# A change to a kernel

A Trainium2 kernel in Tile for eight cores. Each change is traced through the code before it is run; then its result is given, and at the end why.

## The inputs

From the reference program:

~~~python
D_MODEL = 1024
BATCH = 1
SEQ = 512
DEPTH = 1
HEAD_DIM = 64
NSA_HEADS = D_MODEL // 2 // HEAD_DIM
NSA_KV_GROUPS = 2
CMP_BLOCK = 32
CMP_STRIDE = 16
CMP_HIDDEN = 256
SEL_BLOCK = 64
SEL_TOPN = 16
NSA_WINDOW = 512
SWA_HEADS = D_MODEL // 2 // HEAD_DIM
SWA_KV_HEADS = 2
SWA_WINDOW = 128
REL_BUCKETS = 32
REL_MAX_DIST = 128
MEM_LEN = 256
XATTN_HEADS = 4
XATTN_HEAD_DIM = D_MODEL // XATTN_HEADS
D_FF = ((8 * D_MODEL // 3 + 127) // 128) * 128
NSA_WIDTH = NSA_HEADS * HEAD_DIM
NSA_KV_WIDTH = NSA_KV_GROUPS * HEAD_DIM
SWA_WIDTH = SWA_HEADS * HEAD_DIM
SWA_KV_WIDTH = SWA_KV_HEADS * HEAD_DIM
IN_WIDTH = NSA_WIDTH + 6 * NSA_KV_WIDTH + 3 * NSA_HEADS + SWA_WIDTH + 2 * SWA_KV_WIDTH + 2 * D_MODEL
Q_BLOCK = 128
EPS = 1e-6
NEG_INF = -1e30
FORCE = 1e4
kernel_name = 'hybrid_nsa_swa_sink_macaron_layer'
~~~

The reference program's inputs, by name, type and shape, before any split over the cores:

~~~text
x: bfloat16 [1, 512, 1024]
mem: bfloat16 [1, 256, 1024]
norm_ffn1: bfloat16 [1, 1024]
w1_gate: bfloat16 [1, 1024, 2816]
w1_up: bfloat16 [1, 1024, 2816]
w1_down: bfloat16 [1, 2816, 1024]
norm_mix: bfloat16 [1, 1024]
w_in: bfloat16 [1, 1024, 4120]
cmp_pe_k: bfloat16 [1, 32, 64]
cmp_w1_k: bfloat16 [1, 2048, 256]
cmp_w2_k: bfloat16 [1, 256, 64]
cmp_pe_v: bfloat16 [1, 32, 64]
cmp_w1_v: bfloat16 [1, 2048, 256]
cmp_w2_v: bfloat16 [1, 256, 64]
attn_sinks: bfloat16 [1, 8]
rel_bias: bfloat16 [32, 16]
w_up_a: bfloat16 [1, 512, 1024]
w_up_b: bfloat16 [1, 512, 1024]
w_out: bfloat16 [1, 1024, 1024]
norm_xattn: bfloat16 [1, 1024]
norm_mem: bfloat16 [1, 1024]
w_xq: bfloat16 [1, 1024, 1024]
w_xkv: bfloat16 [1, 1024, 2048]
w_xo: bfloat16 [1, 1024, 1024]
norm_ffn2: bfloat16 [1, 1024]
w2_gate: bfloat16 [1, 1024, 2816]
w2_up: bfloat16 [1, 1024, 2816]
w2_down: bfloat16 [1, 2816, 1024]
norm_final: bfloat16 [1024]
~~~

## The kernel

This version passes the check below. Parts that the changes do not touch are left out, as marked.

~~~python
import math
from contextlib import ExitStack
import numpy as np
import ml_dtypes
import concourse.bass as bass
from concourse import mybir
BF = mybir.dt.bfloat16
F32 = mybir.dt.float32
H = mybir.dt.float16
ACT = mybir.ActivationFunctionType
ALU = mybir.AluOpType
AX = mybir.AxisListType
GROUPS = [list(range(8))]
ALL = ("core_a", "core_b", "hbm")
D = 1024
EPS = 1e-6
NEG = -1e30
TABW = 1024
# ... lines 19 to 62 left out
def kernel(tc, ins, outs):
    nc = tc.nc
    V, A, PE, G, SP = nc.vector, nc.scalar, nc.tensor, nc.gpsimd, nc.sync
# ... lines 66 to 69 left out
    W = {k: v[0] for k, v in ins.items() if len(v.shape) == 3}
    pid = nc.sync.partition_id()
    pidg = nc.gpsimd.partition_id()
    with ExitStack() as es:
        es.enter_context(tc.manual_schedule())
        sb = es.enter_context(tc.sbuf_pool(name="sb", bufs=1))
        wk = es.enter_context(tc.sbuf_pool(name="wk", bufs=2))
# ... lines 77 to 79 left out
        def S(name, shape, dt=BF, tag=None, bufs=1):
            return sb.tile(shape, dt, name=name, tag=tag or name, bufs=bufs)
        def PS(shape, dt=F32):
            return pp.tile(shape, dt, name="ps", tag="ps")
        def PT(shape, dt=BF):
            return pt.tile(shape, dt, name="pst", tag="pst")
        def preload(f):
            A.preload_act_table(f)
        def fmaj(k):
            return W[k].rearrange("(k p) n -> p k n", p=128)
# ... lines 90 to 94 left out
        A.dma_start(out=rows1[:], in_=ins["norm_ffn1"][0].rearrange("(k p) -> k p", p=128))
        A.dma_start(out=cst[:, 0:128], in_=cst_d[:, 0:128])
        ident, idrev, rep, sel = cst[:, 0:128], cst[:, 128:256], cst[0:64, 256:512], cst[:, 512:536]
        def ffn_w(i, tag):
            t = S(f"wf{i}", [128, 8704], tag=tag)
            return (t[:, 0:2816].rearrange("p (k n) -> p k n", k=8), t[:, 2816:5632].rearrange("p (k n) -> p k n", k=8),
                    t[:, 5632:8704].rearrange("p (k n) -> p k n", k=3))
        def gu_load(i, wg, wu, h):
            for wt, k in ((wg, f"w{i}_gate"), (wu, f"w{i}_up")):
                SP.dma_start(out=wt[:, 4 * h:4 * h + 4, :], in_=fmaj(k)[:, 4 * h:4 * h + 4, :])
# ... lines 105 to 107 left out
        w1g, w1u, w1d = ffn_w(1, "w1")
# ... lines 109 to 114 left out
        G.dma_start(out=cst[:, 128:536], in_=cst_d[:, 128:536])
        rows = S("rows", [44, 128])
        for n, k in enumerate(["norm_mem", "norm_mix", "norm_xattn", "norm_ffn2", "norm_final"]):
            src = ins[k] if k == "norm_final" else ins[k][0]
# ... lines 119 to 121 left out
        relaug = S("relaug", [33, 16])
        V.memset(relaug[:], 1.0)
        G.dma_start(out=relaug[0:32, :], in_=ins["rel_bias"][:, :])
        relp = S("relp", [33, 16])
        sink_bf = S("sinkbf", [128, 2])
# ... lines 127 to 131 left out
        SP.dma_start(out=xo_own[:], in_=x.rearrange("(a i s) d -> s i a d", a=2, s=8)[bass.ds(pid, 1)].squeeze(0))
        onehot = S("onehot", [33, 2 * TABW], tag="wxq")
        SP.dma_start(out=onehot[:], in_=one_d[bass.ds(pid, 1), :, :].squeeze(0))
        cval = S("cval", [128, 2])
        SP.dma_start(out=cval[:], in_=cv_d[bass.ds(pid, 1), :, :].squeeze(0))
        mema = S("mema", [128, 2, D], tag="xa0")
        memt = [mema[:, t, :] for t in range(2)]
        SP.dma_start(out=mema[:], in_=ins["mem"][0].rearrange("(t p) d -> p t d", p=128))
        win = fmaj("w_in")
        wAB = S("wAB", [128, 8, 1280], tag="r1")
        wC = S("wC", [128, 8, 792])
        wkv = S("wkv", [128, 8, 2, 128])
        SP.dma_start(out=wAB[:, :, 512:1280], in_=win[:, :, 512:1280])
        SP.dma_start(out=wC[:, :, 536:792], in_=win[:, :, 1816:2072])
        wGs = S("wGs", [128, 8, 2, 128])
# ... lines 147 to 153 stand in the diff
        def fence(ap):
            SP.dma_start(out=(fence_d if ap.dtype == BF else fence_h)[0:1, 8 * nf[0]:8 * nf[0] + 8], in_=ap)
            nf[0] += 1
        ones = S("ones", [128, 128])
        V.memset(ones[:], 1.0)
        onesh = S("onesh", [128, 128], H)
        V.memset(onesh[:], 1.0)
        epst = S("epst", [128, 1], F32)
        V.memset(epst[:], EPS)
        epss = S("epss", [128, 2], F32)
        V.memset(epss[:, 0:1], EPS / 256)
        V.memset(epss[:, 1:2], EPS / 4096)
# ... lines 166 to 170 left out
        sinkf = S("sinkf", [128, 2], F32)
        nsink = S("nsink", [128, 2], F32)
        kcS = S("kcS", [128, 2, 2, 64], H)
# ... lines 174 to 182 left out
        def gcol(n):
            return gF[:, {3: 0, 1: 8, 2: 16, 4: 24, 5: 32}[n]:][:, 0:8]
        def sumsq(tiles, ss, t0):
            for t, xx in enumerate(tiles):
                junk = S(f"jk{nf[0]}{t0}{t}", [128, D], tag=f"jk{t % 2}")
                if t % 2 == 0:
                    A.activation(junk[:], xx, ACT.Square, accum_out=ss[:, t0 + t:t0 + t + 1])
                else:
                    V.scalar_tensor_tensor(junk[:], xx, 1.0, xx, ALU.mult, ALU.mult, accum_out=ss[:, t0 + t:t0 + t + 1])
        def rdiag(ss, n, nt):
            rt = S(f"rt{n}", [128, nt], F32)
            A.activation(rt[:], ss[:], ACT.Sqrt, bias=epst[:], scale=1.0 / D)
            rr = S(f"rr{n}", [128, nt], F32)
            V.reciprocal(rr[:], rt[:])
            dg = [wk.tile([128, 128], H, name=f"dg{t}", tag=f"dg{t}", bufs=1) for t in range(nt)]
            for t in range(nt):
                V.tensor_scalar(dg[t][:], ident, rr[:, t:t + 1], None, ALU.mult)
            return dg
# ... lines 201 to 219 left out
        def gate_up(wg, wu, mov, ms, hooks=()):
            pg = {m: PS([128, 2, 256]) for m in ms}
            for k in range(8):
                if k >= 2 and k - 2 < len(hooks):
                    hooks[k - 2]()
                for m in ms:
                    for j, wt in enumerate((wg, wu)):
                        PE.matmul(pg[m][:sizes[m], j, :], wt[:, k, 128 * m:128 * m + sizes[m]], mov(k),
                                  start=(k == 0 and j == 0), stop=(k == 7), skip_group_check=True)
            return pg
        def silu(a, pg, ms, rb=None):
            zts, sgs = {}, {}
            for m in ms:
                z = sizes[m]
                sgs[m] = wk.tile([128, 256], H, name="sg", tag="sg", bufs=3)
                gate = pg[m][:z, 0, :]
                if rb is not None:
                    zts[m] = wk.tile([128, 2, 256], H, name="zt", tag="zt", bufs=3)
                    V.tensor_tensor(zts[m][:z].rearrange("p j (r i) -> p j r i", r=8), pg[m][:z].rearrange("p j (r i) -> p j r i", r=8),
                                    rb[:z].unsqueeze(1).to_broadcast([z, 2, 8, 32]), ALU.mult)
                    gate = zts[m][:z, 0, :]
                A.activation(sgs[m][:z], gate, ACT.Silu)
            for m in ms:
                z = sizes[m]
                up = pg[m][:z, 1, :] if rb is None else zts[m][:z, 1, :]
                V.scalar_tensor_tensor(act[a][:z, m, :], up, 0.5 / FS, sgs[m][:z], ALU.mult, ALU.mult)
# ... lines 246 to 253 left out
        def down_out(part, pss):
            for n, ps in enumerate(pss):
                dst = part[:, :, 2 * n:2 * n + 2, :].rearrange("p s f i -> p f s i")
                src = ps[:].rearrange("p f (s i) -> p f s i", s=8)
                if n % 2 == 0:
                    A.copy(dst, src)
                else:
                    V.tensor_copy(dst, src)
        def a2a(cc, recv, part, n):
            return cc.remote_dma_broadcast_einops(recv, part[:].rearrange("p s f i -> p s (f i)"),
                                                  remote_sem=cc.sems[n], rearrange="R p S f -> S p R f")
        def new_act(i):
# ... lines 266 to 299 stand in the diff
                ps = PS([128, 4, 32])
                flat = ps[:].rearrange("p f i -> p (f i)")
                if first is not None:
                    for f4 in range(4):
                        ft = 4 * p + f4
                        PE.matmul(ps[:, f4, :], first[:, 128 * ft:128 * ft + 128], ident[0:32, 0:32],
                                  start=(f4 == 0), stop=False, skip_group_check=True)
                else:
                    PE.matmul(ps[:], idh[:], res[:, 4 * p:4 * p + 4, :], start=True, stop=False, skip_group_check=True)
                out.append(ps)
            for p in range(2):
# ... lines 311 to 314 left out
        tab = S("tab", [8, 2, TABW], tag="wxo")
# ... lines 316 to 318 left out
        bias_t = S("bias", [128, 2, 2, 512])
        bias = [[bias_t[:, g, w, :] for g in range(2)] for w in range(2)]
        ss3 = S("ss3", [128, 2], F32)
        def mid_consts():
            gps = PT([128, 44])
            PE.transpose(gps[:], rows[:], ident[0:44, 0:44])
            V.tensor_copy(idh[:], ident)
            V.tensor_scalar(id32[:], ident, FS, None, ALU.mult)
            V.tensor_copy(gT[:], gps[:])
            V.tensor_copy(gF[:, 0:8], gps[:, 0:8])
            V.tensor_scalar(gF[:, 8:16], gps[:, 8:16], 1.0 / 16, None, ALU.mult)
            V.tensor_scalar(gF[:, 16:24], gps[:, 16:24], 1.0 / 32, None, ALU.mult)
            V.tensor_scalar(gF[:, 24:32], gps[:, 24:32], 1.0 / 16, None, ALU.mult)
# ... lines 332 to 354 stand in the diff
            sumsq([xa[a][:, t, :] for t in range(2)], ss0, 2 * a)
# ... lines 356 to 361 stand in the diff
            for t in range(4):
                PE.matmul(psr[:, t, :], onesh[:], dgs[t][:], start=True, stop=True, skip_group_check=True)
            for a in range(2):
                V.tensor_copy(rrb[:, a, :].rearrange("p (r t q) -> p t q r", r=4, t=2),
                              psr[:, 2 * a:2 * a + 2, :].rearrange("p t (q r) -> p t q r", r=4))
        dgs = []
        mov1 = [lambda k, a=a: hT[a][:, k, :] for a in range(2)]
        stats(0)
        pg0 = gate_up(w1g, w1u, mov1[0], (0, 1, 2), [lambda: None, lambda: (xpose(1), stats0())] + [lambda: None] * 3 + [spread0])
        silu(0, pg0, (0, 1, 2), rrb[:, 0, :].rearrange("p (r i) -> p r i", r=8))
        pg1 = gate_up(w1g, w1u, mov1[1], (0,))
        silu(1, pg1, (0,), rrb[:, 1, :].rearrange("p (r i) -> p r i", r=8))
        rv = [[S(f"recv1{a}{p}", [128, 8, 128], H, tag=f"rv{a}{p}") for p in range(2)] for a in range(2)]
        ka = S("ka", [128, 2, 8, 160], H)
        va = [S(f"va{a}", [128, 3, 2, 128], H) for a in range(2)]
        h2 = S("h2", [128, 2, 8, 32], H, tag="hh", bufs=2)
        x1h = S("x1h", [128, 8, 64], H)
        kmg = S("kmg", [128, 8, 128], H)
        cols = [(wAB, 512), (wAB, 640), (wAB, 768), (wAB, 1024), (wC, 536)]
        big = S("big", [128, 7168], H, tag="w2")
        hB = big[:, 0:4096].rearrange("p (a r f) -> p a r f", a=2, r=8)
        cB = big[:, 4096:6144].rearrange("p (r f) -> p r f", r=8)
        gall = big[:, 6144:7168].rearrange("p (r f) -> p r f", r=8)
        if True:
            es_c = ExitStack()
            cc = es_c.enter_context(tc.collective(replica_groups=GROUPS, shared_outs=[rv[0][0][:], rv[0][1][:], rv[1][0][:], rv[1][1][:], ka[:], va[0][:], va[1][:], big[:]], sems=12))
            inc = [None] * 12
            AI = {(0, 0): 0, (1, 0): 1, (0, 1): 10, (1, 1): 11}
            def down(a, wd, part, p):
                pss = down_mm(a, wd, [4 * p + f for f in range(4)])
                down_out(part[a][p], pss)
                n = AI[a, p]
                inc[n] = a2a(cc, rv[a][p][:], part[a][p], n)
            def get(a):
                for p in range(2):
                    cc.wait_inc(cc.sems[AI[a, p]], inc[AI[a, p]], acquire=[rv[a][p][:]])
            down(0, w1d, part, 0)
# ... lines 399 to 414 stand in the diff
                ps = rsum(rv[a], xo_own[:, a, :])
                sq = wk.tile([128, 8, 32], BF, name="sq", tag="sq", bufs=1)
                for p in range(2):
                    sl = slice(4 * p, 4 * p + 4)
                    V.tensor_tensor(hr[a][p][:], ps[p][:], gcol(1)[:, sl].unsqueeze(2).to_broadcast([128, 4, 32]), ALU.mult)
                    A.activation(sq[:, sl, :], ps[p][:], ACT.Square)
                return ps, sq
            def kproj(a, sq, nxt=None):
                psk = PS([128, 5, 32])
                for k0 in (0, 4):
                    for j, (wt, c0) in enumerate(cols):
                        for k in range(k0, k0 + 4):
                            PE.matmul(psk[:, j, :], wt[:, k, c0:c0 + 128], hr[a][k // 4][:, k % 4, :], start=(k == 0 and j == 0), stop=(k == 7),
                                      skip_group_check=True)
                    if k0 == 0:
                        psn = PT([128, 32], F32)
                        for k in range(8):
                            PE.matmul(psn[:], ones[:], sq[:, k, :], start=(k == 0), stop=(k == 7))
                rt = wk.tile([128, 32], F32, name="frt", tag="frt")
                A.activation(rt[:], psn[:], ACT.Sqrt, bias=epss[:, 0:1], scale=1.0 / (256 * D))
                if nxt is not None:
                    preload(nxt)
                rr = wk.tile([128, 32], F32, name="frr", tag="frr")
                V.reciprocal(rr[:], rt[:])
                kown = wk.tile([128, 160], H, name="kown", tag="kown")
                V.tensor_tensor(kown[:].rearrange("p (j i) -> p j i", j=5), psk[:], rr[:].unsqueeze(1).to_broadcast([128, 5, 32]), ALU.mult)
                inc[2 + 2 * a] = cc.remote_dma_broadcast_einops(ka[:, a], kown[:], remote_sem=cc.sems[2 + 2 * a], repeat="R p f -> S p R f")
                for p in range(2):
                    V.tensor_tensor(h2[:, a, 4 * p:4 * p + 4, :], hr[a][p][:], rr[:].unsqueeze(1).to_broadcast([128, 4, 32]), ALU.mult)
            def vproj(a):
                psv = PS([96, 128])
                for k in range(8):
                    for j, (wt, c0) in enumerate([(wAB, 896), (wAB, 1152), (wC, 664)]):
                        PE.matmul(psv[32 * j:32 * j + 32, :], h2[:, a, k, :], wt[:, k, c0:c0 + 128], start=(k == 0), stop=(k == 7),
                                  skip_group_check=True)
                vown = wk.tile([96, 128], H, name="vown", tag="vown")
                A.copy(vown[:], psv[:])
# ... lines 452 to 468 stand in the diff
                for t in range(2):
                    PE.matmul(ps[:, 128 * t:128 * t + 128], memt[t][:, 128 * ft:128 * ft + 128], dg3[t][:], start=True, stop=True)
                if ft % 2:
# ... lines 472 to 544 stand in the diff
            out = [PS([128, 4, 64]) for _ in range(2)]
            if res is not None:
                for p in range(2):
                    PE.matmul(out[p][:].rearrange("p f i -> p (f i)"), idh[:], res[:, 4 * p:4 * p + 4, :].rearrange("p f i -> p (f i)"),
                              start=True, stop=False, skip_group_check=True)
            for p, kh in order:
                if 4 * kh >= kk:
                    continue
                for f in range(4):
                    for k in range(4 * kh, 4 * kh + 4):
                        PE.matmul(out[p][:, f, :], wt[:, k, 512 * p + 128 * f:512 * p + 128 * f + 128], src[:, k, :],
                                  start=(res is None and k == 0 and f == 0), stop=(k == kk - 1), skip_group_check=True)
                if done is not None and 4 * kh + 4 == kk:
                    done(p, out[p])
            return out
        oTa = S("oTa", [128, 4, 64], H)
        oTb = S("oTb", [128, 4, 64], H)
        kcT = S("kcT", [128, 31], H)
        vc = S("vc", [31, 2, 64], H)
# ... lines 564 to 569 stand in the diff
                if i0 < i1:
                    yield 256 * h + 8 * i0 - k0, 8 * (i1 - i0), ka[64 * g:64 * g + 64, h, :, 32 * j + i0:32 * j + i1].rearrange("p r i -> p i r")
        def stage1(u):
            br, half, g = u
            hg = 2 * half + g
            q, kj, k0 = (qb, 4, KB0[half]) if br == 3 else (qa, 1 + br, 0)
            n = NK[half] - k0
            ps = PS([128, 512])
            PE.matmul(ps[:, :n], idrev, bias[br == 3][g][:, 512 - n:512], start=True, stop=False, skip_group_check=True)
            for o, w, kv in kview(g, kj, k0, NK[half]):
                PE.matmul(ps[:, o:o + w], q[64 * g:64 * g + 64, half].rearrange("p m i -> p (m i)"), kv, start=False, stop=True,
                          skip_group_check=True)
            nm = NMT[:, hg, br:br + 1]
# ... lines 583 to 589 stand in the diff
            nb = (n + 127) // 128
            w = min(n, 128)
            tp = PT([128, 4, 128], H)
            for b in range(nb):
                PE.transpose(tp[:w, b, :], P[:, 128 * b:128 * b + w], idh[:])
            pT = wk.tile([128, 4, 128], H, name="pT", tag="pT", bufs=3)
            if u[0] == 3:
                A.copy(pT[:w, :nb, :], tp[:w, :nb, :])
            else:
                V.tensor_copy(pT[:w, :nb, :], tp[:w, :nb, :])
            return pT, nb
        def stage3(u, pT, nb, oo):
            br, half, g = u
            for b in range(nb):
# ... lines 604 to 606 left out
                else:
                    kb = KB0[half] // 128 if br == 3 else 0
                    PE.matmul(oo, pT[:, b, :], va[(kb + b) // 2][:, br - 1, (kb + b) % 2, 64 * g:64 * g + 64], start=(b == 0), stop=(b == nb - 1),
                              skip_group_check=True)
# ... lines 611 to 615 left out
        P_ = {}
        def s1(u):
            P_[u] = stage1(u)
        def tr(u):
            P_[u] = stage2(u, *P_[u])
        def ov(u):
            stage3(u, *P_[u], seg(u[1], u[0], u[2]))
        def seg(half, br, g):
            return oo[1 - half if br == 3 else half][:, 2 * br - 2 + g, :]
        o16s = [wk.tile([128, 64], H, name="o16", tag="o16", bufs=4) for _ in range(4)]
        es_o = [wk.tile([128, 2], F32, name="es_o", tag="es_o", bufs=2) for _ in range(2)]
        def swa(half):
            hs = slice(2 * half, 2 * half + 2)
            es_in = wk.tile([128, 2], F32, name="es_in", tag="es_in")
            V.tensor_tensor(es_in[:], NMT[:, hs, 3], sinkf[:], ALU.add)
            A.activation(es_o[half][:], es_in[:], ACT.Exp)
        def swa_out(half):
            hs = slice(2 * half, 2 * half + 2)
            V.tensor_tensor(SCT[:, hs, 3], DEN[:, hs, 3], es_o[half][:], ALU.add)
# ... lines 635 to 664 stand in the diff
            for ht in range(2):
                for m in range(2):
# ... lines 667 to 712 stand in the diff
            PE.matmul(psh[:].rearrange("p a n -> p (a n)"), idh[:], cB[:, r, :], start=(r == 0), stop=(r == 7))
        s1((1, 1, 1))
        tr((3, 1, 1))
        ov((3, 1, 0))
        swa(1)
        pbias = S("pbias", [128, 4], F32)
        V.tensor_copy(pbias[:], psh[:, :, 62])
        hx = S("hx", [128, 4, 62], F32, tag="jk0")
        V.tensor_tensor(hx[:], psh[:, :, 0:62], pbias[:].unsqueeze(2).to_broadcast([128, 4, 62]), ALU.add)
        hu = S("hu", [128, 4, 62], F32, tag="jk1")
        s1((2, 1, 0))
        V.scalar_tensor_tensor(hu[:], hx[:], 0.044715, hx[:], ALU.mult, ALU.mult)
        V.scalar_tensor_tensor(hu[:], hu[:], 1.0, hx[:], ALU.add, ALU.mult)
        tr((1, 1, 0))
        hth = S("hth", [128, 4, 62], F32, tag="xown")
# ... lines 728 to 734 stand in the diff
        tr((1, 1, 1))
        ov((1, 1, 0))
        psc = PS([128, 31])
        for g in range(2):
            for ht in range(2):
                PE.matmul(psc[64 * g:64 * g + 64, :], cw2[:, 0, ht, :], hid[:, ht, g, :], start=(ht == 0), stop=(ht == 1))
        A.activation(kcT[:], psc[:], ACT.Copy, scale=0.5)
        psw = PS([31, 2, 64])
        for g in range(2):
            for ht in range(2):
                PE.matmul(psw[:, g, :], hid[:, 2 + ht, g, :], cw2[:, 1, ht, :], start=(ht == 0), stop=(ht == 1))
        A.activation(vc[:], psw[:], ACT.Copy, scale=0.5)
        gate_part(1, 1)
        inc[9] = cc.remote_dma_broadcast_einops(gall, gsh[:], remote_sem=cc.sems[9], rearrange="R p S f -> S p R f")
        cc.wait_inc(cc.sems[9], inc[9], acquire=[gall])
        es_c.close()
        with tc.collective(replica_groups=GROUPS, shared_outs=[mkv[:]], sems=1) as cc:
            i2 = cc.remote_dma_broadcast_einops(mkv[:], kvo[:], remote_sem=cc.sems[0], repeat="R p f -> S p R f")
            cc.wait_inc(cc.sems[0], i2, acquire=[mkv[:]])
# ... lines 754 to 804 left out
        for half in range(2):
            for g in range(2):
                PE.matmul(ooC[:, 2 * half + g, :], pTC[:CN[half], 2 * half + g, :], vc[:CN[half], g, :], start=True, stop=True,
                          skip_group_check=True)
# ... lines 809 to 821 left out
        for p in range(2):
            sl = slice(4 * p, 4 * p + 4)
# ... lines 824 to 826 left out
        for p in range(2):
            sl = slice(4 * p, 4 * p + 4)
# ... lines 829 to 833 left out
        sq2 = wk.tile([128, 8, 64], BF, name="sq", tag="sq", bufs=1)
        def out2(p, ps):
            sl = slice(4 * p, 4 * p + 4)
# ... lines 837 to 839 left out
        psq = lin(wxq, 8, xg2)
# ... lines 841 to 897 left out
        sq4 = wk.tile([128, 8, 64], BF, name="sq", tag="sq", bufs=1)
        def out3(p, ps):
            sl = slice(4 * p, 4 * p + 4)
# ... lines 901 to 905 left out
        with tc.collective(replica_groups=GROUPS, shared_outs=[hAt[:], rrA[:]], sems=3) as cc:
            incs = []
            def out3x(p, ps):
                out3(p, ps)
                incs.append(cc.remote_dma_broadcast_einops(hA[p], xg4[p][:].rearrange("p f i -> p (f i)"),
                                                           remote_sem=cc.sems[p], repeat="R p f -> S p R f"))
# ... lines 912 to 915 left out
            rt4 = wk.tile([128, 64], F32, name="frt", tag="frt")
# ... lines 917 to 920 left out
            ir = cc.remote_dma_broadcast_einops(rrA[:], rr4[:], remote_sem=cc.sems[2], repeat="R p f -> S p R f")
# ... lines 922 to 924 left out
            for p in range(2):
                cc.wait_inc(cc.sems[p], incs[p], acquire=[hA[p]])
            fence(hA[0][0:1, 7, 0:8])
            down_load(2, w2d)
            cc.wait_inc(cc.sems[2], ir, acquire=[rrA[:]])
# ... lines 930 to 936 left out
        ov = outs[0][0].rearrange("(a i r) d -> a i r d", a=2, r=8)
# ... lines 938 to 941 left out
        with tc.collective(replica_groups=GROUPS, shared_outs=[rv2[0][0][:], rv2[0][1][:], rv2[1][0][:], rv2[1][1][:], yat[0][:], yat[1][:]], sems=8) as cc:
# ... lines 943 to 948 left out
            def get2(a):
                for p in range(2):
                    n, i = inc2[a, p]
                    cc.wait_inc(cc.sems[n], i, acquire=[rv2[a][p][:]])
            def tail1(a):
                ps = rsum(rv2[a], None, x3h[:, :, 32 * a:32 * a + 32])
                sq = wk.tile([128, 8, 32], BF, name="sq", tag="sq", bufs=1)
# ... lines 956 to 974 left out
            def gather(a):
                iy = []
                for p in range(2):
                    n = (2, 3, 6, 7)[2 * a + p]
                    iy.append((n, cc.remote_dma_broadcast_einops(yat[a][:, p], yt[a][p], remote_sem=cc.sems[n], repeat="R p f -> S p R f")))
                for p in range(2):
                    cc.wait_inc(cc.sems[iy[p][0]], iy[p][1], acquire=[yat[a][:, p]])
# ... lines 982 to 1003 left out
~~~

## The check

Each version is built for the chip and then run in the instruction-level simulator with its race detector on. The run must end, and the outputs must be finite and agree with the reference within bounds. A version can fail by a data race, a semaphore race, a deadlock, NaN or inf, wrong values, a read of memory that it has not written, or a refusal by the build. The simulator fills memory that was never written with NaN and refuses most reads of bytes that still belong to an earlier tile. Tile gives a tile its slot at its first write; tiles of one tag take their slots in the order in which the code first writes them, while other ready work may be reordered; a deadlock over slots is found when the kernel is built. The race detector takes semaphore waits and drains, with what follows from them, as order. Queue order serves between TensorE's matmuls and transposes, except in the row-tile case below; on another engine it does not order a compute instruction's write after an earlier compute instruction's read, whatever the distance. It also counts as data races, when nothing orders them, two engines on one PSUM bank and 32-partition quadrant, reads included; two matmuls from different row tiles of one tiling mode into one bank and quadrant; and two Pool instructions in which different Q7 cores both read or both write the same 16 partitions, the cores being counted from each operand's start partition. A wait on an engine's compute instruction covers its earlier compute instructions. Most reads of SBUF or PSUM bytes last written under another tensor's name are refused, padding included.

## Change 1, to the kernel above

~~~diff
--- before.py
+++ after.py
@@ -147,7 +147,7 @@
         def wgs_load(j):
             SP.dma_start(out=wGs[:, :, j, :],
                          in_=W["w_in"][:, 2072 + D * j:2072 + D * j + D].rearrange("(k p) (c n) -> c p k n", p=128, c=8)[bass.ds(pid, 1)].squeeze(0))
-        wgs_load(0)
+        SP.dma_start(out=wAB[:, 0:4, 0:512], in_=win[:, 0:4, 0:512])
         fence_d = dr.tile([1, 256], BF, name="fence_d")
         fence_h = dr.tile([1, 256], H, name="fence_h")
         nf = [0]
@@ -266,34 +266,6 @@
             for a in range(2):
                 act[a] = S(f"act{i}{a}", [128, 3, 256], H, tag=f"act{a}")
             return [[S(f"part{i}_{a}{p}", [128, 8, 4, 32], H, tag=f"part{a}{p}") for p in range(2)] for a in range(2)]
-        class norm:
-            def __init__(self, n, xs, Wd):
-                self.Wd = Wd
-                gc = gcol(n)
-                sq = wk.tile([128, 8, Wd], BF, name="sq", tag="sq", bufs=1)
-                self.xg = wk.tile([128, 8, Wd], F32, name="xg", tag="xg", bufs=1)
-                self.sq = sq
-                for p in range(2):
-                    A.activation(sq[:, 4 * p:4 * p + 4, :], xs[p], ACT.Square)
-                for p in (1, 0):
-                    sl = slice(4 * p, 4 * p + 4)
-                    V.tensor_tensor(self.xg[:, sl, :], xs[p], gc[:, sl].unsqueeze(2).to_broadcast([128, 4, Wd]), ALU.mult)
-            def mm(self):
-                self.ps = PS([128, self.Wd])
-                for k in range(8):
-                    PE.matmul(self.ps[:], ones[:], self.sq[:, k, :], start=(k == 0), stop=(k == 7))
-            def post(self, nxt, dsts):
-                rt = wk.tile([128, self.Wd], F32, name="frt", tag="frt")
-                A.activation(rt[:], self.ps[:], ACT.Sqrt, bias=epst[:], scale=1.0 / D)
-                if nxt is not None:
-                    preload(nxt)
-                rr = wk.tile([128, self.Wd], F32, name="frr", tag="frr")
-                V.reciprocal(rr[:], rt[:])
-                for dst, fs, ts in dsts:
-                    nf_, nt_ = fs.stop - fs.start, ts.stop - ts.start
-                    V.tensor_tensor(dst, self.xg[:, fs, ts], rr[:, ts].unsqueeze(1).to_broadcast([128, nf_, nt_]), ALU.mult)
-        def halves(t):
-            return [t[:, 0:4, :], t[:, 4:8, :]]
         def rsum(recv, first=None, res=None):
             out = []
             for p in range(2):
@@ -332,23 +304,24 @@
             V.tensor_scalar(gF[:, 32:40], gps[:, 32:40], 1.0 / 64, None, ALU.mult)
             V.tensor_copy(kcS[:, :, :, 62], gT[:, 40:44].rearrange("p (j m) -> p j m", j=2))
             V.memset(kcS[:, :, :, 63], 0.0)
-            V.tensor_copy(sinkf[:], sink_bf[:])
-            V.tensor_copy(relp[:].rearrange("p (w h g) -> p w h g", w=2, h=4), relaug[:].rearrange("p (w g h) -> p w h g", w=2, g=2))
-            V.tensor_scalar(nsink[:], sinkf[:], -1.0, None, ALU.mult)
         def mid_tab(w, hh):
             ps = PT([8, 512], F32)
             PE.matmul(ps[:], relp[:, 8 * w:8 * w + 8],
                       onehot[:, w * TABW + 512 * hh:w * TABW + 512 * hh + 512], start=True, stop=True)
-            V.tensor_copy(tab[:, w, 512 * hh:512 * hh + 512], ps[:])
+            A.copy(tab[:, w, 512 * hh:512 * hh + 512], ps[:])
         def bias_load():
             SP.dma_start(out=tabd[:], in_=tab[:])
-            SP.dma_start(out=wC[:, 0:4, 0:536], in_=win[:, 0:4, 1280:1816])
+            SP.dma_start(out=wC[:, 4:8, 0:536], in_=win[:, 4:8, 1280:1816])
             tap = tabd[:]
             for hd in range(4):
                 SP.dma_start(out=bias_t[32 * hd:32 * hd + 32].rearrange("p g w n -> p (g w) n"),
                              in_=bass.AP(tap.tensor, tap.offset + hd * 4 * TABW, [[8, 32], [TABW, 4], [1, 512]]))
         xpose(0)
         warm(6)
+        def sink_consts():
+            V.tensor_copy(sinkf[:], sink_bf[:])
+            V.tensor_copy(relp[:].rearrange("p (w h g) -> p w h g", w=2, h=4), relaug[:].rearrange("p (w g h) -> p w h g", w=2, g=2))
+            V.tensor_scalar(nsink[:], sinkf[:], -1.0, None, ALU.mult)
         part = new_act(1)
         rrb = S("rrb", [128, 2, 256], F32, tag="kmg")
         def stats(a):
@@ -356,6 +329,7 @@
         def stats0():
             stats(1)
             dgs.extend(rdiag(ss0, 0, 4))
+            sink_consts()
             preload(ACT.Silu)
         def spread0():
             psr = PT([128, 4, 128], F32)
@@ -399,16 +373,11 @@
             down(0, w1d, part, 1)
             get(0)
             fence(rv[0][1][0:1, 7, 0:8])
-            for j in range(2):
-                SP.dma_start(out=wkv[:, :, j, :],
-                             in_=W["w_xkv"].rearrange("(k p) (j c n) -> c p k j n", p=128, j=2, c=8)[bass.ds(pid, 1), :, :, j, :].squeeze(0))
-            wgs_load(1)
+            SP.dma_start(out=wAB[:, 4:8, 0:512], in_=win[:, 4:8, 0:512])
+            SP.dma_start(out=wC[:, 0:4, 0:536], in_=win[:, 0:4, 1280:1816])
+            sumsq(memt, ss3, 0)
             pg1 = gate_up(w1g, w1u, mov1[1], (1,), [mid_consts, lambda: mid_tab(0, 0), lambda: mid_tab(0, 1)])
             silu(1, pg1, (1,), rrb[:, 1, :].rearrange("p (r i) -> p r i", r=8))
-            sumsq(memt, ss3, 0)
-            pg1 = gate_up(w1g, w1u, mov1[1], (2,), [lambda: mid_tab(1, 0), lambda: mid_tab(1, 1)])
-            silu(1, pg1, (2,), rrb[:, 1, :].rearrange("p (r i) -> p r i", r=8))
-            bias_load()
             preload(ACT.Sqrt)
             hr = [[S(f"hr{a}{p}", [128, 4, 32], H) for p in range(2)] for a in range(2)]
             def kvraw(a):
@@ -452,17 +421,31 @@
                 inc[3 + 2 * a] = cc.remote_dma_broadcast_einops(va[a][:].rearrange("p t b c -> p (t b) c"), vown[:],
                                                                 remote_sem=cc.sems[3 + 2 * a],
                                                                 repeat="R (x i) c -> S (i R) x c", sizes={"i": 16, "x": 6})
+            def hb_send(a):
+                inc[6 + a] = cc.remote_dma_broadcast_einops(hB[:, a], h2[:, a].rearrange("p f i -> p (f i)"), remote_sem=cc.sems[6 + a],
+                                                            repeat="R p f -> S p R f")
             def keep(a, ps):
                 for p in range(2):
                     A.activation(x1h[:, 4 * p:4 * p + 4, 32 * a:32 * a + 32], ps[p][:], ACT.Copy, scale=2.0)
             ps1, sq1 = kvraw(0)
+            dg3 = []
+            def stats3():
+                dg3.extend(rdiag(ss3, 3, 2))
+                preload(ACT.Silu)
+            pg1 = gate_up(w1g, w1u, mov1[1], (2,), [lambda: mid_tab(1, 0), lambda: mid_tab(1, 1), lambda: kproj(0, sq1), stats3])
+            silu(1, pg1, (2,), rrb[:, 1, :].rearrange("p (r i) -> p r i", r=8))
+            bias_load()
+            vproj(0)
+            keep(0, ps1)
             down(1, w1d, part, 0)
-            kproj(0, sq1)
             down(1, w1d, part, 1)
-            keep(0, ps1)
+            preload(ACT.Sqrt)
             get(1)
-            dg3 = rdiag(ss3, 3, 2)
-            vproj(0)
+            hb_send(0)
+            fence(rv[1][1][0:1, 7, 0:8])
+            for j in range(2):
+                SP.dma_start(out=wkv[:, :, j, :],
+                             in_=W["w_xkv"].rearrange("(k p) (j c n) -> c p k j n", p=128, j=2, c=8)[bass.ds(pid, 1), :, :, j, :].squeeze(0))
             memT = S("memT", [128, 8, 256], H)
             for ft in range(8):
                 ps = PS([128, 256])
@@ -472,73 +455,20 @@
                     A.activation(memT[:, ft, :], ps[:], ACT.Copy, scale=gcol(3)[:, ft:ft + 1])
                 else:
                     V.tensor_scalar(memT[:, ft, :], ps[:], gcol(3)[:, ft:ft + 1], None, ALU.mult)
-            fence(rv[1][1][0:1, 7, 0:8])
-            SP.dma_start(out=wC[:, 4:8, 0:536], in_=win[:, 4:8, 1280:1816])
-            for hh in range(2):
-                SP.dma_start(out=wAB[:, 4 * hh:4 * hh + 4, 0:512], in_=win[:, 4 * hh:4 * hh + 4, 0:512])
             kvo = S("kvo", [128, 512], H)
-            ps1, sq1 = kvraw(1)
-            psm = PS([128, 2, 256])
-            for k in range(8):
-                PE.matmul(psm[:, 0, :], wkv[:, k, 0, :], memT[:, k, :], start=(k == 0), stop=(k == 7))
-            kproj(1, sq1, ACT.Exp)
-            for t in range(2):
-                for k in range(8):
-                    PE.matmul(psm[:, 1, 128 * t:128 * t + 128], memT[:, k, 128 * t:128 * t + 128], wkv[:, k, 1, :], start=(k == 0), stop=(k == 7))
-            vproj(1)
-            keep(1, ps1)
-            A.copy(kvo[:], psm[:].rearrange("p a n -> p (a n)"))
             for a in (0,):
                 cc.wait_inc(cc.sems[2 + 2 * a], inc[2 + 2 * a], acquire=[ka[:, a]])
                 cc.wait_inc(cc.sems[3 + 2 * a], inc[3 + 2 * a], acquire=[va[a][:]])
-            V.tensor_copy(kmg[:].rearrange("p r (j i) -> p r j i", j=2)[:, :, :, 0:32], ka[:, 0, :, 0:64].rearrange("p r (j i) -> p r j i", j=2))
-            for a in range(2):
-                inc[6 + a] = cc.remote_dma_broadcast_einops(hB[:, a], h2[:, a].rearrange("p f i -> p (f i)"), remote_sem=cc.sems[6 + a],
-                                                            repeat="R p f -> S p R f")
-            cc.wait_inc(cc.sems[4], inc[4], acquire=[ka[:, 1]])
-            cc.wait_inc(cc.sems[5], inc[5], acquire=[va[1][:]])
         qa = S("qa", [128, 2, 4, 32], H)
         qb = S("qb", [128, 2, 4, 32], H)
-        def qproj(q, wt, c0):
-            psq = PS([128, 4, 64])
+        def qproj(q, wt, c0, a):
+            psq = PS([128, 4, 32])
             for m in range(4):
                 for g in range(2):
                     for k in range(8):
-                        PE.matmul(psq[64 * g:64 * g + 64, m, :], wt[:, k, c0 + 256 * g + 64 * m:c0 + 256 * g + 64 * m + 64], h2[:, :, k, :],
+                        PE.matmul(psq[64 * g:64 * g + 64, m, :], wt[:, k, c0 + 256 * g + 64 * m:c0 + 256 * g + 64 * m + 64], h2[:, a, k, :],
                                   start=(k == 0), stop=(k == 7))
-            V.tensor_scalar(q[:], psq[:].rearrange("p m (a i) -> p a m i", a=2), 0.125, None, ALU.mult)
-        cw1 = S("cw1", [128, 2, 2, 256], tag="xa1")
-        cw2 = S("cw2", [128, 2, 2, 64])
-        for j, k in enumerate("kv"):
-            SP.dma_start(out=cw1[:, j], in_=W[f"cmp_w1_{k}"].rearrange("(m p) n -> p m n", p=128))
-            SP.dma_start(out=cw2[:, j], in_=W[f"cmp_w2_{k}"].rearrange("(m p) n -> p m n", p=128))
-        fence(ka[0:1, 1, 7, 0:8])
-        late = []
-        def pace(dst, src, probe):
-            SP.dma_start(out=dst, in_=src)
-            late.append(probe)
-            if len(late) >= 2:
-                fence(late[-2])
-        wup = S("wup", [128, 2, 4, D], tag="r1")
-        for j, k in ((1, "w_up_b"), (0, "w_up_a")):
-            for hh in range(2):
-                pace(wup[:, j, 2 * hh:2 * hh + 2], fmaj(k)[:, 2 * hh:2 * hh + 2], wup[0:1, j, 2 * hh:2 * hh + 1, 0:8])
-        wout = S("wout", [128, 8, D], tag="w1")
-        wxq = S("wxq", [128, 8, D])
-        wxo = S("wxo", [128, 8, D])
-        rowsl = [(wt, k, i) for wt, k in ((wout, "w_out"), (wxq, "w_xq"), (wxo, "w_xo")) for i in range(8)]
-        for n in range(0, 24, 3):
-            grp = rowsl[n:n + 3]
-            while grp:
-                wt, k, i = grp[0]
-                c = sum(1 for e in grp if e[1] == k)
-                SP.dma_start(out=wt[:, i:i + c, :], in_=fmaj(k)[:, i:i + c, :])
-                grp = grp[c:]
-            late.append(wt[0:1, i:i + 1, 0:8])
-            fence(late[-2])
-        w2g, w2u, w2d = ffn_w(2, "w2")
-        for hh in range(2):
-            gu_load(2, w2g, w2u, hh)
+            V.tensor_scalar(q[:, a], psq[:], 0.125, None, ALU.mult)
         KM = [(0, 0), (1, 0), (0, 1), (1, 1)]
         MK = [(0, 0), (0, 1), (1, 0), (1, 1)]
         def lin(wt, kk, src, order=KM, res=None, done=None):
@@ -564,6 +494,26 @@
         NMT = S("nmt", [128, 4, 4], F32)
         DEN = S("dent", [128, 4, 4], F32)
         SCT = S("sct", [128, 4, 4], F32)
+        PX = {}
+        def s1a(brs):
+            for g in range(2):
+                ps = PS([128, 2, 256])
+                for n, br in enumerate(brs):
+                    q, kj = (qb, 4) if br == 3 else (qa, 1 + br)
+                    PE.matmul(ps[:, n, :], idrev, bias[br == 3][g][:, 256:512], start=True, stop=False, skip_group_check=True)
+                    PE.matmul(ps[:, n, :], q[64 * g:64 * g + 64, 0].rearrange("p m i -> p (m i)"),
+                              ka[64 * g:64 * g + 64, 0, :, 32 * kj:32 * kj + 32].rearrange("p r i -> p i r"), start=False, stop=True,
+                              skip_group_check=True)
+                    PX[br, g] = ps[:, n, :]
+                nm = NMT[:, g, brs[0]:brs[-1] + 1]
+                V.tensor_reduce(nm, ps[:, 0:len(brs), :], AX.X, ALU.max, negate=True)
+                if brs == (3,):
+                    V.tensor_tensor(nm, nm, nsink[:, g:g + 1], ALU.min)
+        def s1b(br):
+            for g in range(2):
+                P = wk.tile([128, 512], H, name="P", tag="P", bufs=4)
+                A.activation(P[:, 0:256], PX[br, g], ACT.Exp, bias=NMT[:, g, br:br + 1], accum_out=DEN[:, g, br:br + 1])
+                P_[br, 0, g] = (P, 256)
         def kview(g, j, k0, k1):
             for h in range(2):
                 i0, i1 = max(k0 // 8, 32 * h) - 32 * h, min(k1 // 8, 32 * h + 32) - 32 * h
@@ -583,7 +533,7 @@
             V.tensor_reduce(nm, ps[:, :n], AX.X, ALU.max, negate=True)
             if br == 3:
                 V.tensor_tensor(nm, nm, nsink[:, g:g + 1], ALU.min)
-            P = wk.tile([128, 512], H, name="P", tag="P", bufs=3)
+            P = wk.tile([128, 512], H, name="P", tag="P", bufs=4)
             A.activation(P[:, :n], ps[:, :n], ACT.Exp, bias=nm, accum_out=DEN[:, hg, br:br + 1])
             return P, n
         def stage2(u, P, n):
@@ -635,30 +585,96 @@
             V.reciprocal(SCT[:, hs, 3], SCT[:, hs, 3])
             for g in range(2):
                 V.tensor_scalar(o16s[2 * half + g][:], seg(half, 3, g), SCT[:, 2 * half + g, 3:4], None, ALU.mult)
-        qproj(qb, wC, 24)
-        s1((3, 0, 0))
-        V.tensor_copy(kmg[:].rearrange("p r (j i) -> p r j i", j=2)[:, :, :, 32:64], ka[:, 1, :, 0:64].rearrange("p r (j i) -> p r j i", j=2))
-        for j in range(2):
-            for g in range(2):
-                for p in range(2):
-                    G.tensor_copy(kcS[64 * p:64 * p + 64, j, :, 31 * g:31 * g + 31],
-                                  kmg[64 * g:64 * g + 64, bass.ds((pidg % 2) * 4 + p, 2, 2), bass.ds(pidg // 2 + 64 * j, 31, 2)])
-        s1((3, 0, 1))
-        qproj(qa, wAB, 0)
-        tr((3, 0, 0))
+        if True:
+            qproj(qb, wC, 24, 0)
+            ps1, sq1 = kvraw(1)
+            s1a((3,))
+            kproj(1, sq1, ACT.Exp)
+            hb_send(1)
+            cc.wait_inc(cc.sems[4], inc[4], acquire=[ka[:, 1]])
+            fence(ka[0:1, 1, 7, 0:8])
+            wgs_load(0)
+            wgs_load(1)
+            cw1 = S("cw1", [128, 2, 2, 256], tag="xa1")
+            cw2 = S("cw2", [128, 2, 2, 64])
+            for j, k in enumerate("kv"):
+                SP.dma_start(out=cw1[:, j], in_=W[f"cmp_w1_{k}"].rearrange("(m p) n -> p m n", p=128))
+                SP.dma_start(out=cw2[:, j], in_=W[f"cmp_w2_{k}"].rearrange("(m p) n -> p m n", p=128))
+            s1b(3)
+            qproj(qa, wAB, 0, 0)
+            vproj(1)
+            s1a((1, 2))
+            s1b(1)
+            tr((3, 0, 0))
+            tr((3, 0, 1))
+            s1b(2)
+            keep(1, ps1)
+            cc.wait_inc(cc.sems[5], inc[5], acquire=[va[1][:]])
+            for jj in range(2):
+                V.tensor_copy(kmg[:].rearrange("p r (j i) -> p r j i", j=2)[:, :, :, 32 * jj:32 * jj + 32], ka[:, jj, :, 0:64].rearrange("p r (j i) -> p r j i", j=2))
+            for j in range(2):
+                for g in range(2):
+                    for p in range(2):
+                        G.tensor_copy(kcS[64 * p:64 * p + 64, j, :, 31 * g:31 * g + 31],
+                                      kmg[64 * g:64 * g + 64, bass.ds((pidg % 2) * 4 + p, 2, 2), bass.ds(pidg // 2 + 64 * j, 31, 2)])
+            psm = PS([128, 2, 256])
+            for k in range(8):
+                PE.matmul(psm[:, 0, :], wkv[:, k, 0, :], memT[:, k, :], start=(k == 0), stop=(k == 7))
+            ov((3, 0, 0))
+            ov((3, 0, 1))
+            tr((1, 0, 0))
+            tr((1, 0, 1))
+            for t in range(2):
+                for k in range(8):
+                    PE.matmul(psm[:, 1, 128 * t:128 * t + 128], memT[:, k, 128 * t:128 * t + 128], wkv[:, k, 1, :], start=(k == 0), stop=(k == 7))
+            qproj(qb, wC, 24, 1)
+            ov((1, 0, 0))
+            ov((1, 0, 1))
+            tr((2, 0, 0))
+            tr((2, 0, 1))
+            A.copy(kvo[:], psm[:].rearrange("p a n -> p (a n)"))
+            swa(0)
+            swa_out(0)
+            s1((3, 1, 0))
+            qproj(qa, wAB, 0, 1)
+            ov((2, 0, 0))
+            ov((2, 0, 1))
+            s1((3, 1, 1))
         psg = PS([64, 24])
         for a in range(2):
             for k in range(8):
                 PE.matmul(psg[32 * a:32 * a + 32], h2[:, a, k, :], wC[:, k, 0:24], start=(k == 0), stop=(k == 7))
         gth = S("gth", [64, 24], H)
         A.activation(gth[:], psg[:], ACT.Tanh, scale=0.5)
-        tr((3, 0, 1))
-        s1((1, 0, 0))
-        ov((3, 0, 0))
-        s1((1, 0, 1))
-        ov((3, 0, 1))
+        fence(ka[0:1, 1, 7, 0:8])
+        late = []
+        def pace(dst, src, probe):
+            SP.dma_start(out=dst, in_=src)
+            late.append(probe)
+            if len(late) >= 2:
+                fence(late[-2])
+        wup = S("wup", [128, 2, 4, D], tag="r1")
+        for j, k in ((1, "w_up_b"), (0, "w_up_a")):
+            for hh in range(2):
+                pace(wup[:, j, 2 * hh:2 * hh + 2], fmaj(k)[:, 2 * hh:2 * hh + 2], wup[0:1, j, 2 * hh:2 * hh + 1, 0:8])
+        wout = S("wout", [128, 8, D], tag="w1")
+        wxq = S("wxq", [128, 8, D])
+        wxo = S("wxo", [128, 8, D])
+        rowsl = [(wt, k, i) for wt, k in ((wout, "w_out"), (wxq, "w_xq"), (wxo, "w_xo")) for i in range(8)]
+        for n in range(0, 24, 3):
+            grp = rowsl[n:n + 3]
+            while grp:
+                wt, k, i = grp[0]
+                c = sum(1 for e in grp if e[1] == k)
+                SP.dma_start(out=wt[:, i:i + c, :], in_=fmaj(k)[:, i:i + c, :])
+                grp = grp[c:]
+            late.append(wt[0:1, i:i + 1, 0:8])
+            fence(late[-2])
+        w2g, w2u, w2d = ffn_w(2, "w2")
+        for hh in range(2):
+            gu_load(2, w2g, w2u, hh)
         cpart = S("cpart", [128, 4, 64], H)
-        gsh = S("gsh", [128, 8, 128], H, tag="part0")
+        gsh = S("gsh", [128, 8, 128], H, tag="part00")
         mkv = S("mkv", [128, 8, 512], H, tag="hT")
         psp = PS([128, 4, 64])
         for j in range(2):
@@ -667,46 +683,30 @@
                     PE.matmul(psp[:, 2 * j + ht, :], cw1[:, j, m, 128 * ht:128 * ht + 128], kcS[:, j, m, :], start=(m == 0), stop=(m == 1))
         V.tensor_copy(cpart[:], psp[:])
         inc[8] = cc.remote_dma_broadcast_einops(cB, cpart[:].rearrange("p a n -> p (a n)"), remote_sem=cc.sems[8], repeat="R p f -> S p R f")
+        s1((1, 1, 0))
+        tr((3, 1, 0))
         gt = PS([128, 2, 24])
         for half in range(2):
             PE.matmul(gt[:, half, :], rep[:, 128 * half:128 * half + 128], gth[:], start=True, stop=True)
-        s1((2, 0, 0))
-        tr((1, 0, 0))
         gsel = S("gsel", [128, 2, 24], F32)
         for half in range(2):
             V.scalar_tensor_tensor(gsel[:, half, :], gt[:, half, :], 1.0, sel, ALU.add, ALU.mult)
         graw = S("graw", [128, 2, 6], F32)
         V.tensor_reduce(graw[:], gsel[:].rearrange("p a (b h) -> p a b h", h=4), AX.X, ALU.add)
-        s1((2, 0, 1))
-        tr((1, 0, 1))
-        ov((1, 0, 0))
         gates = S("gates", [128, 2, 3, 2], F32)
         V.tensor_scalar(gates[:], graw[:].rearrange("p a (b g) -> p a b g", g=2), 0.5, None, ALU.mult)
         for half in range(2):
             V.tensor_scalar(gates[:, half, 0, :], gates[:, half, 0, :], cval[:, half:half + 1], None, ALU.mult)
-        s1((3, 1, 0))
-        tr((2, 0, 0))
-        ov((1, 0, 1))
-        swa(0)
-        swa_out(0)
         for a in range(2):
             cc.wait_inc(cc.sems[6 + a], inc[6 + a], acquire=[hB[:, a]])
-        psx = {}
-        def gate_part(j, h):
-            if h == 0:
-                psx[j] = PS([128, 2, 8, 32])
-            for k in range(4 * h, 4 * h + 4):
-                PE.matmul(psx[j][:], wGs[:, k, j, :], hB[:, :, :, 32 * k:32 * k + 32], start=(k == 0), stop=(k == 7))
-            if h == 1:
-                A.activation(gsh[:, :, 64 * j:64 * j + 64].rearrange("p r (a i) -> p a r i", a=2), psx[j][:], ACT.Tanh, scale=0.5)
+        def gate_part(j, a):
+            ps = PS([128, 8, 32])
+            for k in range(8):
+                PE.matmul(ps[:], wGs[:, k, j, :], hB[:, a, :, 32 * k:32 * k + 32], start=(k == 0), stop=(k == 7))
+            c = 64 * j + 32 * a
+            A.activation(gsh[:, :, c:c + 32], ps[:], ACT.Tanh, scale=0.5)
         gate_part(0, 0)
-        s1((3, 1, 1))
-        tr((2, 0, 1))
-        ov((2, 0, 0))
-        gate_part(0, 1)
-        s1((1, 1, 0))
-        tr((3, 1, 0))
-        ov((2, 0, 1))
+        gate_part(1, 0)
         cc.wait_inc(cc.sems[8], inc[8], acquire=[cB])
         psh = PS([128, 4, 64])
         for r in range(8):
@@ -728,7 +728,7 @@
         A.activation(hth[:], hu[:], ACT.Tanh, scale=math.sqrt(2.0 / math.pi))
         s1((2, 1, 1))
         ov((3, 1, 1))
-        gate_part(1, 0)
+        gate_part(0, 1)
         hid = S("hid", [128, 4, 2, 31], H)
         V.scalar_tensor_tensor(hid[:].rearrange("p a g n -> p (a g n)"), hth[:].rearrange("p a n -> p (a n)"), 1.0,
                                hx[:].rearrange("p a n -> p (a n)"), ALU.add, ALU.mult)
~~~

### Trace

1. Hunks in order.
   - SP loads `wAB[:, 0:4, 0:512]` where `wgs_load(0)` stood.
   - `norm` and `halves` are deleted.
   - `sinkf`, `relp` and `nsink` move to `sink_consts`. `mid_tab` evacuates with `A.copy`. `bias_load` takes `wC[:, 4:8, 0:536]`.
   - After `get(0)` come the other halves of `wAB` and `wC`, and `sumsq(memt)`.
   - The `m=2` gate_up now follows `kvraw(0)` and carries hooks `kproj(0, sq1)` and `stats3`. `hb_send` is split out, and `wkv` loads after `get(1)`.
   - `qproj` goes per half. `s1a`/`s1b` handle half 0, and tag `P` goes from 3 to 4 buffers.
   - A new block reorders `kvraw(1)`, `kproj(1)`, `psm` and attention. The weight loads come later, with one more fence.
   - `gsh` moves to tag `part00`. `gate_part` runs per half `a`.

2. Weight pieces. `wAB` columns 0:512 arrive as k 0:4 at the start and 4:8 after `get(0)`. `wC` columns 0:536 arrive as 0:4 after `get(0)` and 4:8 in `bias_load`. The first readers are `qproj(qb, wC, 24, 0)` and `qproj(qa, wAB, 0, 0)`, both later. `kproj` and `vproj` read only `wAB` 512 and up and `wC` 536 and up, loaded at the start. `wGs` j=0 and j=1 load before `gate_part(0, 0)`. `wkv` loads before `psm`. All bytes are written first.

3. Moved constants. `relp` reads `relaug[:]`, whose row 32 comes from the memset and rows 0:32 from the DMA, both earlier in the code. `sink_consts` is called from `stats0`, a hook of `pg0`, before `mid_tab(0, 0)`. `nsink` is next read in `s1a((3,))`. `gcol(1)` in `kvraw(0)` follows `mid_consts`, a hook of the earlier `pg1`. `A.copy` from PSUM to a bf16 SBUF tile is a legal ScalarE move.

4. Hooks of the `m=2` gate_up. Hooks run at k=2,3,4,5, and four are given. At k=4, `kproj(0, sq1)` issues matmuls into `psk` and `psn` while `pg[2]` is open. Does a `start=True` there clear the open sum? The Trainium skill's PSUM page confines the clear to one bank and the quadrants written, and live tiles hold separate banks, so `pg[2]` keeps its bits. PE waits there for `hr` and `sq1`, from V and A work issued earlier. `stats3` fills `dg3` before `memT` reads `dg3[t]`. Tags `dg0` and `dg1` were last read by `spread0`, earlier. The `jk` names use `nf[0]`=1 and differ from those of `stats`, which used 0.

5. `sq` has one buffer. `kvraw(0)` writes it and `kproj(0)` reads it; `kvraw(1)` writes next, after that reader in code. `kproj(1)` reads that one. No cycle.

6. `hb_send(0)` reads `h2[:, 0]` while `kproj(1)` writes `h2[:, 1]`: disjoint bytes. The destination `hB` lies in `big`, named in `shared_outs`. `inc[6]` and `inc[7]` use separate semaphores and both are awaited before `gate_part`. `inc[4]` is set in `kproj(1)` before its wait, and `inc[5]` in `vproj(1)` before its wait. Every core sends before it waits, so no cross-core cycle appears.

7. `s1a` values. For half 0 the old width was `NK[0]`, with `bias[...][:, 512 - n:512]`; the new code fixes 256. `kview` over h=0 with k1=256 gives i0=0, i1=32, and the same `ka[.., 0, :, 32*kj:32*kj+32]`. The new `va` use stays at `(kb+b)//2` = 0 for two blocks. For `brs=(1, 2)`, n=0 completes its group before n=1's `start=True` clears the bank's bits; data stay. `tensor_reduce` over `ps[:, 0:2, :]` gives two columns, matching `NMT[:, g, 1:3]`. A reads the bank only after V's `nm`, so V and A are ordered. `idrev` uses all 128 rows and q uses one 64-row tile fixed by `g`; different `g` have different tiles, so two row tiles of one mode do not meet in a bank.

8. Slots of `P`. `s1b(3)` takes 2 and `s1b(1)` takes 2, giving four. `tr((3, 0, 0))` and `tr((3, 0, 1))` release two before `s1b(2)` writes two more. Later, `s1` of (3,1,0), (3,1,1) and (1,1,0) gives at most three live before `tr((3, 1, 0))`. `pT` with three buffers: two at a time in half 0, then at most three ahead of their `ov`. Closed.

9. PSUM tag `ps`. At `kproj(1)` the live tiles are `ps1` (2, until `keep(1)`), `PX[3, g]` (2, until `s1b(3)`) and `psk`: five. With only four buffers, `psk` would wait for `s1b(3)`, which sits behind `rt` on ACT, which needs `psn`, behind `psk` on PE: a cycle. The pool sizes are in left-out lines 77 to 79, so this rests open. The other peak is two `ps1`, two `PX`, `psq` and `psv`, where `psq` and `psv` drain to V and A without a cycle. After `keep(1)`: `psm`, two `oo` banks, one `psq` and the `ps` tiles of `s1`; the `PX[2, g]` pair fell at `s1b(2)`, before it. Eight banks allow six here beside two for `pst`, but the printed lines do not state the split.

10. `qproj` per half. `psq[64g.., m, :]` is [64, 32] and moving `h2[:, a, k, :]` is [128, 32]. `q[:, a]` is [128, 4, 32], the old layout after its rearrange. `qb[:, 1]` is written before `s1((3, 1, 0))`, and `qa[:, 1]` before `s1((1, 1, 0))`. `psm` columns are finished groups in their own bank. `kvo` is copied after both parts.

11. `gate_part` and `gsh`. Columns c = 64j+32a are 0, 64, 32, 96; the fourth call, `gate_part(1, 1)`, stands in unchanged text. All 128 columns are written before the send. Tag `part00` holds 8·4·32·2 = 2048 bytes and `gsh` 8·128·2 = 2048, so no padding is read. The earlier tile `part1_00` was read last by the first `a2a`, and the next user comes after `gsh` is sent.

12. SP order. `w2g` shares tag `w2` with `big`, so its load waits for the `gall` work; nothing printed after it on SP is needed before that. `wup` (tag `r1`) follows all `wAB` readers, and `wout` (tag `w1`) follows `down(1, …, 1)`. `cw1` on `xa1` follows the readers of `xa[1]`. Printed fences number about 16, and 8·32 = 256 columns leave room. `kmg` on the tag of `rrb` is written after `silu(1, pg1, (2,))`, the last `rrb` reader. The Pool copies are unaltered and follow both `kmg` writes.

13. Left-out lines could call `norm` or `halves`; no printed line does. `rdiag`, `lin` and explicit `rt4` code serve the later norms.

14. Weighing: no fault is certain. The riskiest new access is the fifth `ps` tile at `kproj(1)`; it resolves if the pool holds five or more, which eight banks allow. The riskiest data access is `gate_part` on `hB`, closed by `cc.wait_inc(cc.sems[6 + a], inc[6 + a], acquire=[hB[:, a]])`. The forecast is a pass, with a slot deadlock as the residual risk.

Verdict before the run: it passes the check (chance of passing: 80 in 100).

### Result

The version passed the check.

## Why change 1 passed

A near version deadlocked:

~~~text
concourse.bass_interp.DeadlockException: Deadlock detected!
Tile wup_738 (needed by I-739, InstDMACopy from kernel.py::475) is waiting for a slot of tag 'r1' of pool 'sb' (bufs=1); all of that tag's slots are held by wAB_158.
If the tiles on a line above must be live at the same time, raise bufs= for their tag or give some of them another tag.
Core 0, ins I-740, InstDMACopy from kernel.py::475 deadlocked waiting for instruction I-739, InstDMACopy from kernel.py::475 to start in instruction I-740
Core 0, ins I-741, InstDMACopy from kernel.py::155 deadlocked waiting for instruction I-739, InstDMACopy from kernel.py::475 to complete in instruction I-741
[cut]
~~~

From that version to this one (the hunks that bear on the fault; 3 others are left out):

~~~diff
--- before.py
+++ after.py
@@ -470,31 +470,4 @@
                                   start=(k == 0), stop=(k == 7))
             V.tensor_scalar(q[:, a], psq[:], 0.125, None, ALU.mult)
-        fence(ka[0:1, 1, 7, 0:8])
-        late = []
-        def pace(dst, src, probe):
-            SP.dma_start(out=dst, in_=src)
-            late.append(probe)
-            if len(late) >= 2:
-                fence(late[-2])
-        wup = S("wup", [128, 2, 4, D], tag="r1")
-        for j, k in ((1, "w_up_b"), (0, "w_up_a")):
-            for hh in range(2):
-                pace(wup[:, j, 2 * hh:2 * hh + 2], fmaj(k)[:, 2 * hh:2 * hh + 2], wup[0:1, j, 2 * hh:2 * hh + 1, 0:8])
-        wout = S("wout", [128, 8, D], tag="w1")
-        wxq = S("wxq", [128, 8, D])
-        wxo = S("wxo", [128, 8, D])
-        rowsl = [(wt, k, i) for wt, k in ((wout, "w_out"), (wxq, "w_xq"), (wxo, "w_xo")) for i in range(8)]
-        for n in range(0, 24, 3):
-            grp = rowsl[n:n + 3]
-            while grp:
-                wt, k, i = grp[0]
-                c = sum(1 for e in grp if e[1] == k)
-                SP.dma_start(out=wt[:, i:i + c, :], in_=fmaj(k)[:, i:i + c, :])
-                grp = grp[c:]
-            late.append(wt[0:1, i:i + 1, 0:8])
-            fence(late[-2])
-        w2g, w2u, w2d = ffn_w(2, "w2")
-        for hh in range(2):
-            gu_load(2, w2g, w2u, hh)
         KM = [(0, 0), (1, 0), (0, 1), (1, 1)]
         MK = [(0, 0), (0, 1), (1, 0), (1, 1)]
@@ -673,4 +647,31 @@
         gth = S("gth", [64, 24], H)
         A.activation(gth[:], psg[:], ACT.Tanh, scale=0.5)
+        fence(ka[0:1, 1, 7, 0:8])
+        late = []
+        def pace(dst, src, probe):
+            SP.dma_start(out=dst, in_=src)
+            late.append(probe)
+            if len(late) >= 2:
+                fence(late[-2])
+        wup = S("wup", [128, 2, 4, D], tag="r1")
+        for j, k in ((1, "w_up_b"), (0, "w_up_a")):
+            for hh in range(2):
+                pace(wup[:, j, 2 * hh:2 * hh + 2], fmaj(k)[:, 2 * hh:2 * hh + 2], wup[0:1, j, 2 * hh:2 * hh + 1, 0:8])
+        wout = S("wout", [128, 8, D], tag="w1")
+        wxq = S("wxq", [128, 8, D])
+        wxo = S("wxo", [128, 8, D])
+        rowsl = [(wt, k, i) for wt, k in ((wout, "w_out"), (wxq, "w_xq"), (wxo, "w_xo")) for i in range(8)]
+        for n in range(0, 24, 3):
+            grp = rowsl[n:n + 3]
+            while grp:
+                wt, k, i = grp[0]
+                c = sum(1 for e in grp if e[1] == k)
+                SP.dma_start(out=wt[:, i:i + c, :], in_=fmaj(k)[:, i:i + c, :])
+                grp = grp[c:]
+            late.append(wt[0:1, i:i + 1, 0:8])
+            fence(late[-2])
+        w2g, w2u, w2d = ffn_w(2, "w2")
+        for hh in range(2):
+            gu_load(2, w2g, w2u, hh)
         cpart = S("cpart", [128, 4, 64], H)
         gsh = S("gsh", [128, 8, 128], H, tag="part00")
~~~

The tightest place is the `r1` slot. `wup` takes `wAB`'s only buffer, so its first DMA waits for the last reader of `wAB`. That reader is now `qproj(qa, wAB, 0, 1)`, late in the new block.

In this version `pace(wup[...], ...)` stands after that call and after `gth`. Everything SP does for the earlier work is already queued ahead of it, so the wait ends. The near version wrote `wup` right after defining `qproj`, before `kproj(1)`, `vproj(1)`, `hb_send(1)` and every `qproj` call. Its message names the slot: `wup_738` waits for `r1`, "all of that tag's slots are held by wAB_158", and I-740 and the fence I-741 queue behind I-739.

The return link is cut from the message. Likely it runs through `s1((3, 1, 0))`. That call needs the second half of `ka`, which arrives through `kproj(1)`, and it stands ahead of the last `wAB` reader on PE. The printed lines do not show what kept that call waiting while SP waited.

The earlier passing kernel also wrote `wup` before `qproj(qa, wAB, 0)`. There `kproj(1)`, `vproj(1)`, both `hB` sends and the `ka` wait already stood above the loads, and no remaining `wAB` reader needed SP work placed after them.

The deciding rule is the message's: a tile waits until its tag's slot is free. The near version gave no program.

On a chip. No chip run of this version is shown, and a pass in the simulator leaves that open.

The trace in hindsight. The forecast was right. Step 12 decided it, with "`wup` (tag `r1`) follows all `wAB` readers", though step 14 ranked the `ps` pool as the riskier slot. Step 9 left open whether the `ps` pool holds five tiles and guessed the split of banks; the pass settles that no deadlock arises there. Step 7 took `NK[0]` as 256, and step 11 the next user of `part00`, from left-out lines. Step 13 left a use of `norm` or `halves` open, and the pass closes it.

To carry over. When readers of a single-buffer tile are moved later and the engine issues in the written order, as under `tc.manual_schedule()` here, move the first write of the next tile of that tag below the last of them, raise `bufs=` or give one of the tiles another tag, or show that no remaining reader needs work queued behind that write on the same engine, here SP.
